# Router logits computed in four column tiles of the PE array and summed by a second matmul, with a wider one-hot matrix

A Trainium2 kernel in raw Bass, reviewed for correctness before it was run.

## The reference

~~~python
import jax, jax.numpy as jnp
from jax import lax
import numpy as np
D_MODEL = 1024
BATCH = 1
SEQ = 256
DEPTH = 1
DEC_BATCH = 8
DEC_SEQ = 16
PAST_LEN = 128
CHUNK = 64
D_RNN = D_MODEL
N_LRU_BLOCKS = 16
LRU_BLOCK = D_RNN // N_LRU_BLOCKS
CONV_WIDTH = 4
LRU_C = 8.0
MLP_CHUNK = 128
N_MLP_GROUPS = 4
MLP_GROUP_DIM = D_MODEL // 8
D_MLP = N_MLP_GROUPS * MLP_GROUP_DIM
SPLITS = (D_RNN, 2 * D_RNN, 2 * D_RNN + D_MLP, 2 * D_RNN + 2 * D_MLP, 2 * D_RNN + 2 * D_MLP + D_MODEL)
N_IN = 2 * D_RNN + 2 * D_MLP + 2 * D_MODEL
N_EXPERTS = 32
TOP_K = 4
D_EXPERT = D_MODEL
SWIGLU_LIMIT = 7.0
SWIGLU_ALPHA = 1.702
MOE_BLOCK = 128
RMS_EPS = 1e-6
LN_EPS = 1e-5
kernel_name = "hawk_gmlp_moe_streaming_step"
def rms_norm(x, g):
    xf = x.astype(jnp.float32)
    y = xf * lax.rsqrt(jnp.mean(xf * xf, axis=-1, keepdims=True) + RMS_EPS)
    return (y * g.astype(jnp.float32)).astype(x.dtype)
def layer_norm(x, g, b):
    xf = x.astype(jnp.float32)
    mu = jnp.mean(xf, axis=-1, keepdims=True)
    xc = xf - mu
    y = xc * lax.rsqrt(jnp.mean(xc * xc, axis=-1, keepdims=True) + LN_EPS)
    return (y * g.astype(jnp.float32) + b.astype(jnp.float32)).astype(x.dtype)
def causal_conv(xb, buf, conv_w, conv_b):
    S = xb.shape[1]
    xp = jnp.concatenate([buf.astype(xb.dtype), xb], axis=1)
    y = conv_b
    for k in range(CONV_WIDTH):
        y = y + xp[:, k:k + S] * conv_w[k]
    return y, xp[:, -(CONV_WIDTH - 1):]
def rg_lru(xc, h0, start, w_rg, b_rg, w_ig, b_ig, lru_lambda):
    B, S, _ = xc.shape
    xblk = xc.reshape(B, S, N_LRU_BLOCKS, LRU_BLOCK)
    r = jax.nn.sigmoid((jnp.einsum('bshi,hij->bshj', xblk, w_rg).reshape(B, S, D_RNN) + b_rg).astype(jnp.float32))
    i = jax.nn.sigmoid((jnp.einsum('bshi,hij->bshj', xblk, w_ig).reshape(B, S, D_RNN) + b_ig).astype(jnp.float32))
    log_a = -LRU_C * r * jax.nn.softplus(-lru_lambda.astype(jnp.float32))
    a = jnp.exp(log_a)
    mult = jnp.sqrt(jnp.maximum(1.0 - jnp.exp(2.0 * log_a), 0.0))
    pos = start + jnp.arange(S)
    mult = jnp.where((pos == 0)[None, :, None], 1.0, mult)
    bterm = mult * i * xc.astype(jnp.float32)
    bterm = bterm.at[:, 0].add(a[:, 0] * h0.astype(jnp.float32))
    def combine(left, right):
        a1, b1 = left
        a2, b2 = right
        return a1 * a2, a2 * b1 + b2
    _, h = lax.associative_scan(combine, (a, bterm), axis=1)
    return h, h[:, -1]
def chunk_spatial_mix(v, w_s, b_s):
    B, S = v.shape[0], v.shape[1]
    n_chunks = -(-S // MLP_CHUNK)
    pad = n_chunks * MLP_CHUNK - S
    vp = jnp.pad(v, ((0, 0), (0, pad), (0, 0), (0, 0)))
    vp = vp.reshape(B, n_chunks, MLP_CHUNK, N_MLP_GROUPS, MLP_GROUP_DIM)
    mask = jnp.tril(jnp.ones((MLP_CHUNK, MLP_CHUNK), dtype=bool))
    ws = jnp.where(mask[None], w_s, 0)
    out = jnp.einsum('gts,bcsgd->bctgd', ws, vp) + b_s.T[None, None, :, :, None]
    return out.reshape(B, n_chunks * MLP_CHUNK, N_MLP_GROUPS, MLP_GROUP_DIM)[:, :S]
def mixer(xn, conv_buf, h0, start, w_in, conv_w, conv_b, w_rg, b_rg, w_ig, b_ig, lru_lambda,
          ln_v_g, ln_v_b, w_s, b_s, w_proj_a, w_proj_b, w_out):
    B, S, _ = xn.shape
    z = xn @ w_in
    xa, ga, u, v, gate_a, gate_b = jnp.split(z, SPLITS, axis=-1)
    xc, new_buf = causal_conv(xa, conv_buf, conv_w, conv_b)
    h, h_last = rg_lru(xc, h0, start, w_rg, b_rg, w_ig, b_ig, lru_lambda)
    ya = (h * jax.nn.gelu(ga.astype(jnp.float32))).astype(xn.dtype) @ w_proj_a
    u = jax.nn.gelu(u)
    v = layer_norm(jax.nn.gelu(v), ln_v_g, ln_v_b)
    vmix = chunk_spatial_mix(v.reshape(B, S, N_MLP_GROUPS, MLP_GROUP_DIM), w_s, b_s).reshape(B, S, D_MLP)
    yb = (u * vmix) @ w_proj_b
    merged = jax.nn.sigmoid(gate_a) * ya + jax.nn.sigmoid(gate_b) * yb
    return merged @ w_out, new_buf, h_last, v
def moe(x2d, w_router, b_router, w_gate_up, b_gate_up, w_down, b_down):
    T, D = x2d.shape
    n_assign = T * TOP_K
    n_blocks = -(-(n_assign + N_EXPERTS * (MOE_BLOCK - 1)) // MOE_BLOCK)
    n_rows = n_blocks * MOE_BLOCK
    logits = (x2d @ w_router + b_router).astype(jnp.float32)
    top_logits, top_idx = lax.top_k(logits, TOP_K)
    gates = jax.nn.softmax(top_logits, axis=-1)
    flat_e = top_idx.reshape(-1).astype(jnp.int32)
    order = jnp.argsort(flat_e)
    sorted_e = flat_e[order]
    counts = jnp.bincount(flat_e, length=N_EXPERTS)
    padded = (counts + MOE_BLOCK - 1) // MOE_BLOCK * MOE_BLOCK
    grp_start = jnp.cumsum(counts) - counts
    pad_end = jnp.cumsum(padded)
    pad_start = pad_end - padded
    dest = pad_start[sorted_e] + jnp.arange(n_assign) - grp_start[sorted_e]
    row_tok = jnp.full((n_rows,), T, jnp.int32).at[dest].set((order // TOP_K).astype(jnp.int32))
    row_gate = jnp.zeros((n_rows,), jnp.float32).at[dest].set(gates.reshape(-1)[order])
    blk_exp = jnp.minimum(jnp.searchsorted(pad_end, jnp.arange(n_blocks) * MOE_BLOCK, side='right'), N_EXPERTS - 1)
    x_pad = jnp.concatenate([x2d, jnp.zeros((1, D), x2d.dtype)], axis=0)
    def expert_block(args):
        tok, e = args
        hb = x_pad[tok]
        gu = (hb @ w_gate_up[e] + b_gate_up[e]).astype(jnp.float32)
        gate, up = gu[:, :D_EXPERT], gu[:, D_EXPERT:]
        gate = jnp.minimum(gate, SWIGLU_LIMIT)
        up = jnp.clip(up, -SWIGLU_LIMIT, SWIGLU_LIMIT)
        act = (up + 1.0) * (gate * jax.nn.sigmoid(SWIGLU_ALPHA * gate))
        return (act.astype(x2d.dtype) @ w_down[e] + b_down[e]).astype(jnp.float32)
    outs = lax.map(expert_block, (row_tok.reshape(n_blocks, MOE_BLOCK), blk_exp))
    y = jnp.zeros((T + 1, D), jnp.float32).at[row_tok].add(outs.reshape(n_rows, D) * row_gate[:, None])
    return y[:T].astype(x2d.dtype)
def layer(x, conv_buf, h0, start, norm1_g, w_in, conv_w, conv_b, w_rg, b_rg, w_ig, b_ig, lru_lambda,
          ln_v_g, ln_v_b, w_s, b_s, w_proj_a, w_proj_b, w_out, norm2_g, w_router, b_router,
          w_gate_up, b_gate_up, w_down, b_down):
    B, S, D = x.shape
    mix, new_buf, h_last, v_rows = mixer(rms_norm(x, norm1_g), conv_buf, h0, start, w_in, conv_w, conv_b,
                                         w_rg, b_rg, w_ig, b_ig, lru_lambda, ln_v_g, ln_v_b, w_s, b_s,
                                         w_proj_a, w_proj_b, w_out)
    x = x + mix
    x = x + moe(rms_norm(x, norm2_g).reshape(B * S, D), w_router, b_router,
                w_gate_up, b_gate_up, w_down, b_down).reshape(B, S, D)
    return x, new_buf, h_last, v_rows
def setup_inputs(seed: int = 0) -> dict:
    key = jax.random.key(seed)
    ks = iter(jax.random.split(key, 40))
    def nrm(shape, scale):
        return jax.random.normal(next(ks), shape, jnp.float32) * scale
    u_a = jax.random.uniform(next(ks), (DEPTH, D_RNN), jnp.float32, minval=0.9, maxval=0.999)
    return {
        "x_prompt": nrm((BATCH, SEQ, D_MODEL), 1.0),
        "x_sample": nrm((DEC_BATCH, DEC_SEQ, D_MODEL), 1.0),
        "state_conv": nrm((DEPTH, DEC_BATCH, CONV_WIDTH - 1, D_RNN), 1.0),
        "state_h": nrm((DEPTH, DEC_BATCH, D_RNN), 0.5),
        "norm1_g": 1.0 + nrm((DEPTH, D_MODEL), 0.02),
        "w_in": nrm((DEPTH, D_MODEL, N_IN), D_MODEL ** -0.5),
        "conv_w": nrm((DEPTH, CONV_WIDTH, D_RNN), CONV_WIDTH ** -0.5),
        "conv_b": nrm((DEPTH, D_RNN), 0.01),
        "w_rg": nrm((DEPTH, N_LRU_BLOCKS, LRU_BLOCK, LRU_BLOCK), LRU_BLOCK ** -0.5),
        "b_rg": nrm((DEPTH, D_RNN), 0.01),
        "w_ig": nrm((DEPTH, N_LRU_BLOCKS, LRU_BLOCK, LRU_BLOCK), LRU_BLOCK ** -0.5),
        "b_ig": nrm((DEPTH, D_RNN), 0.01),
        "lru_lambda": jnp.log(u_a) - jnp.log1p(-u_a),
        "ln_v_g": 1.0 + nrm((DEPTH, D_MLP), 0.02),
        "ln_v_b": nrm((DEPTH, D_MLP), 0.01),
        "w_s": nrm((DEPTH, N_MLP_GROUPS, MLP_CHUNK, MLP_CHUNK), MLP_CHUNK ** -0.5),
        "b_s": 1.0 + nrm((DEPTH, N_MLP_GROUPS, MLP_CHUNK), 0.1),
        "w_proj_a": nrm((DEPTH, D_RNN, D_MODEL), D_RNN ** -0.5),
        "w_proj_b": nrm((DEPTH, D_MLP, D_MODEL), D_MLP ** -0.5),
        "w_out": nrm((DEPTH, D_MODEL, D_MODEL), D_MODEL ** -0.5),
        "norm2_g": 1.0 + nrm((DEPTH, D_MODEL), 0.02),
        "w_router": nrm((DEPTH, D_MODEL, N_EXPERTS), D_MODEL ** -0.5),
        "b_router": nrm((DEPTH, N_EXPERTS), 0.01),
        "w_gate_up": nrm((DEPTH, N_EXPERTS, D_MODEL, 2 * D_EXPERT), D_MODEL ** -0.5),
        "b_gate_up": nrm((DEPTH, N_EXPERTS, 2 * D_EXPERT), 0.01),
        "w_down": nrm((DEPTH, N_EXPERTS, D_EXPERT, D_MODEL), D_EXPERT ** -0.5),
        "b_down": nrm((DEPTH, N_EXPERTS, D_MODEL), 0.01),
        "final_norm_g": 1.0 + nrm((D_MODEL,), 0.02),
    }
def reference(x_prompt, x_sample, state_conv, state_h, norm1_g, w_in, conv_w, conv_b, w_rg, b_rg,
              w_ig, b_ig, lru_lambda, ln_v_g, ln_v_b, w_s, b_s, w_proj_a, w_proj_b, w_out, norm2_g,
              w_router, b_router, w_gate_up, b_gate_up, w_down, b_down, final_norm_g):
    yp, ys = x_prompt, x_sample
    conv_p, h_p, conv_s, h_s, v_s = [], [], [], [], []
    for l in range(DEPTH):
        lp = (norm1_g[l], w_in[l], conv_w[l], conv_b[l], w_rg[l], b_rg[l], w_ig[l], b_ig[l], lru_lambda[l],
              ln_v_g[l], ln_v_b[l], w_s[l], b_s[l], w_proj_a[l], w_proj_b[l], w_out[l], norm2_g[l],
              w_router[l], b_router[l], w_gate_up[l], b_gate_up[l], w_down[l], b_down[l])
        nb = yp.shape[0]
        yp, buf_p, hl_p, _ = layer(yp, jnp.zeros((nb, CONV_WIDTH - 1, D_RNN), yp.dtype),
                                   jnp.zeros((nb, D_RNN), jnp.float32), 0, *lp)
        conv_p.append(buf_p)
        h_p.append(hl_p)
        ys, buf_s, hl_s, v_rows = layer(ys, state_conv[l], state_h[l], PAST_LEN, *lp)
        conv_s.append(buf_s)
        h_s.append(hl_s)
        v_s.append(v_rows)
    y_prompt = rms_norm(yp, final_norm_g)
    y_sample = rms_norm(ys, final_norm_g)
    return (y_prompt, y_sample, jnp.stack(conv_p), jnp.stack(h_p), jnp.stack(conv_s), jnp.stack(h_s), jnp.stack(v_s))
_drawn_inputs = setup_inputs
def setup_inputs(seed=0):
    import zlib
    import numpy as np
    out = dict(_drawn_inputs(seed))
    spreads = {}
    factors = {'b_rg': 23.801,
     'b_ig': 15.854,
     'ln_v_g': 2.831,
     'ln_v_b': 4.607,
     'b_gate_up': 8.0,
     'b_down': 8.0,
     'final_norm_g': 9.685}
    for name, (base, spread) in spreads.items():
        noise = np.random.default_rng([zlib.crc32(name.encode()), seed]).standard_normal(out[name].shape)
        drawn = base * np.exp(spread * noise) if base else spread * noise
        out[name] = __import__('jax').numpy.asarray(drawn.astype(out[name].dtype))
    for name, factor in factors.items():
        out[name] = (out[name] * factor).astype(out[name].dtype)
    return out
~~~

## The kernel before

This version passed the check below.

Parts that the change does not touch are left out, as marked.

~~~python
from contextlib import ExitStack
import concourse.bass as bass
from concourse import mybir
ALU = mybir.AluOpType
ACT = mybir.ActivationFunctionType
F32 = mybir.dt.float32
F32R = mybir.dt.float32r
BF16 = mybir.dt.bfloat16
I32 = mybir.dt.int32
U32 = mybir.dt.uint32
AX_X = mybir.AxisListType.X
P = 128
D = 1024
CB = D // P
SEQ = 256
ST, SF = 8, 16
T = SEQ + ST * SF
TT = T // P
CW = 4
PADP = CW - 1 + SEQ
PADS = CW - 1 + SF
DM = 512
MG = DM // P
NE = 32
TOPK = 4
LIMIT, ALPHA = 7.0, 1.702
RMS_EPS, LN_EPS = 1e-6, 1e-5
KB = 4
UC = 512
MIX_RING = 2
RAW_RING = 4
MIX_SPLIT = 3
SPLIT_RING = 4
IN_CHUNKS = [5, 0, 1, 2, 3, 4, 6, 7, 8, 9]
NZ = len(IN_CHUNKS) - 1
Z_U = 2
PB_U = Z_U + 2 * NZ
PA_U = PB_U + 2
WO_U = PA_U + 4
MIX_U = WO_U + 4
EXP_U = 12
COMBINE_BANKS = ((2, 2), (1, 0), (0, 6))
GATHER_BANKS = (0, 2, 6, 0)
FAR = 1000.0
G1_R, CBIAS_R, BRG_R, BIG_R, LAM_R, CONVW_R = 0, 8, 16, 24, 32, 40
ROWS = CONVW_R + CW * CB
# ... lines 47 to 51 left out
):
    base = (nc.sbuf_base + 31) // 32 * 32
    with ExitStack() as ctx:
        def at(name, offset, shape, dt=F32):
            return nc.alloc_sbuf_tensor_at(name, shape, dt, offset=base + offset)
        def sem(name):
            return ctx.enter_context(nc.semaphore(name))
# ... lines 59 to 97 left out
        pick = at("pick", 184320, [P, TT, 2, P], F32R)
        pick_t = at("pick_t", 169984, [P, 2, T], F32R)
        wr = at("wr", 173056, [P, CB, NE])
        sel = at("sel", 174080, [2 * NE, P], F32R)
        post = at("post", 174592, [NE, T], F32R)
        xpad = at("xpad", 176128, [P, CB, PADP + ST * PADS])
        yb_h = at("yb_h", 176128, [P, MG, T], F32R)
        yb_l = at("yb_l", 182272, [P, MG, T], F32R)
        bias_raw = at("bias_raw", 176128, [2 * NE, 2 * D])
        xnt = at("xnt", 176128, [P, CB, T])
        u = at("u", 189440, [P, MG, T])
        v = at("v", 195584, [P, TT, DM])
        y = at("y", 189440, [P, TT, D])
        lruw = at("lruw", 201728, [P, 2, CB, P])
        n2b = at("n2b", 201728, [P, D])
        fnb = at("fnb", 65536, [P, D])
        rows = at("rows", 209920, [ROWS, P])
        ident = at("ident", 210432, [P, P])
        iota_s = at("iota_s", 209920, [P, P])
        cols = at("cols", 210944, [P, ROWS])
        tri = at("tri", 211232, [P, P], BF16)
        small = at("small", 211488, [P, 320])
        pos = at("pos", 100352, [P, TT, NE])
        gat = at("gat", 100736, [P, TT, NE])
        h0 = small[:, 0:64].rearrange("p (c b) -> p c b", b=ST)
        st8 = small[:, 64:128]
        pack = at("pack", 100352, [P, CB, 36])
        ones_b = at("ones_b", 101504, [P, P], BF16)
        onehot = at("onehot", 101760, [2 * NE, NE])
        cnt_i = at("cnt_i", 101888, [1, 1], I32)
        slot_p = at("slot_p", 101920, [P, 1])
        pos_e = at("pos_e", 102112, [P, TT, 2])
        gslot = at("gslot", 101952, [P, 1])
        brb = at("brb", 101984, [P, NE])
        lg = at("lg", 126976, [P, TT, NE])
        mx = at("mx", 127360, [P, TT, 8])
        ix = at("ix", 127456, [P, TT, 8], U32)
        ixf = at("ixf", 127552, [P, TT, 8])
        ex = at("ex", 127648, [P, TT, 8])
        oh = at("oh", 127744, [P, TT, TOPK, NE])
        mask = at("mask", 129280, [P, TT, NE], BF16)
        maskf = at("maskf", 129472, [P, TT, NE])
        gat_t = at("gat_t", 129856, [3 * NE, T], F32R)
        gat3 = at("gat3", 131424, [P, TT, 3, NE])
        cnt = at("cnt", 131392, [1, 8])
        xn2 = at("xn2", 139264, [P, TT, D])
        squares = at("squares", 184320, [P, D])
        squares3 = at("squares3", 143360, [P, D])
        lam8 = small[:, 128:152]
        bn = small[:, 152:170].rearrange("p (t k) -> p t k", k=6)
        bnm = small[:, 170:176].rearrange("p (t k) -> p t k", k=2)
        rt = small[:, 192:256]
        ps = ctx.enter_context(nc.psum_tensor("ps", [P, 8, 512], F32))
        x_loaded, rows_loaded = [sem(f"x_loaded{t}") for t in range(TT)], sem("rows_loaded")
        lruw_loaded, ws_loaded, ln_loaded = sem("lruw_loaded"), sem("ws_loaded"), sem("ln_loaded")
        late_loaded, y_loaded, bias_loaded = sem("late_loaded"), sem("y_loaded"), sem("bias_loaded")
        fnb_loaded = sem("fnb_loaded")
        mix_landed = [sem(f"mix_landed{i}") for i in range(MIX_RING)]
        exp_landed = [sem(f"exp_landed{i}") for i in range(RAW_RING)]
        high_done, low_done, unit_used = sem("high_done"), sem("low_done"), sem("unit_used")
        const_ready, pool_step, dve_step = sem("const_ready"), sem("pool_step"), sem("dve_step")
        zeroed = sem("zeroed")
        squared, rstd_in, rstd_out, xs_ready = sem("squared"), sem("rstd_in"), sem("rstd_out"), sem("xs_ready")
        rows_turned, rows_copied, xs_turned, xn_high, xn_ready = (
            sem("rows_turned"), sem("rows_copied"), sem("xs_turned"), sem("xn_high"), sem("xn_ready"))
        lam_in, lam_exp, lam_ln_in, lam_ln, lam_ready = (
            sem("lam_in"), sem("lam_exp"), sem("lam_ln_in"), sem("lam_ln"), sem("lam_ready"))
        z_ready, z_evac, conv_done = sem("z_ready"), sem("z_evac"), sem("conv_done")
        gates_mm, gates_read, decay_ready, mult_in, mult_ready, lru_ready, scanned = (
            sem("gates_mm"), sem("gates_read"), sem("decay_ready"), sem("mult_in"), sem("mult_ready"),
            sem("lru_ready"), sem("scanned"))
        vmix_read = sem("vmix_read")
        v_mm, v_read, ln_in, ln_out, v_ready = sem("v_mm"), sem("v_read"), sem("ln_in"), sem("ln_out"), sem("v_ready")
        ws_turned, ws_ready, vmix_mm, yb_ready = sem("ws_turned"), sem("ws_ready"), sem("vmix_mm"), sem("yb_ready")
        pb_mm, pb_read, pa_mm, mrg_ready, wo_mm, y_ready = (
            sem("pb_mm"), sem("pb_read"), sem("pa_mm"), sem("mrg_ready"), sem("wo_mm"), sem("y_ready"))
        st_packed, st_turned, st_ready = sem("st_packed"), sem("st_turned"), sem("st_ready")
        sq2, r2_in, r2_out, xn2_ready, xn2_turned, xnt_ready, xn2_high = (
            sem("sq2"), sem("r2_in"), sem("r2_out"), sem("xn2_ready"), sem("xn2_turned"), sem("xnt_ready"),
            sem("xn2_high"))
        logits_mm, top_ready, top_exp, mask_ready, pos_mm, pos_ready, post_mm, route_ready = (
            sem("logits_mm"), sem("top_ready"), sem("top_exp"), sem("mask_ready"), sem("pos_mm"),
            sem("pos_ready"), sem("post_mm"), sem("route_ready"))
        zeros_ready = sem("zeros_ready")
        gat_ready, bd_mm = sem("gat_ready"), sem("bd_mm")
        ranks_ready, column_ready = sem("ranks_ready"), sem("column_ready")
        ranks_seen, column_seen = sem("ranks_seen"), sem("column_seen")
        pick_ready, pick_used, sel_ready, sel_used = (
            sem("pick_ready"), sem("pick_used"), sem("sel_ready"), sem("sel_used"))
        gathered, xt_ready, xt_low_ready, out_high, out_ready, pick_t_ready, combined, y_added = (
            sem("gathered"), sem("xt_ready"), sem("xt_low_ready"), sem("out_high"), sem("out_ready"), sem("pick_t_ready"),
            sem("combined"), sem("y_added"))
        clipped, up_clipped, silu_done, act_ready, act_turned, at_high, at_ready, gslot_ready = (
            sem("clipped"), sem("up_clipped"), sem("silu_done"), sem("act_ready"), sem("act_turned"), sem("at_high"),
            sem("at_ready"), sem("gslot_ready"))
        xn2_low, r3_mean = sem("xn2_low"), sem("r3_mean")
        sq3, r3_in, r3_out, out_final, stored = sem("sq3"), sem("r3_in"), sem("r3_out"), sem("out_final"), sem("stored")
        def halves(w):
            return w.rearrange("o (h j p) n -> (o h) p j n", j=KB, p=P)
        win, wpa, wpb, wout = halves(w_in), halves(w_proj_a), halves(w_proj_b), halves(w_out)
        wgu = w_gate_up.rearrange("o e (h j p) n -> (o e) h p j n", j=KB, p=P)
        wdn = w_down.rearrange("o e (h j p) n -> (o e) h p j n", j=KB, p=P)
        def mix_unit(n):
            if n < PB_U:
                c = IN_CHUNKS[n // 2]
                return win[n % 2][:, :, c * UC:(c + 1) * UC]
            if n < PA_U:
                c = n - PB_U
                return wpb[0][:, :, c * UC:(c + 1) * UC]
            w, m = (wpa, n - PA_U) if n < WO_U else (wout, n - WO_U)
            return w[m % 2][:, :, m // 2 * UC:(m // 2 + 1) * UC]
        def exp_unit(e, m):
            if m < 8:
                c = (0, 2, 1, 3)[m // 2]
                w, half = wgu, m % 2
            else:
                c, half, w = m % 2, (m - 8) // 2, wdn
            return w[bass.ds(e, 1), half, :, :, c * UC:(c + 1) * UC].rearrange("o p j n -> (o p) j n")
        def wait_part(eng, ready, parts, k, i, unit):
            if i < parts - 1:
# ... lines 218 to 223 left out
        def _(sp):
# ... lines 225 to 266 left out
            sp.wait_ge(low_done, rounds * (NE * EXP_U) + MIX_U)
            sp.dma_start(fnb[:], final_norm_g.rearrange("(o d) -> o d", o=1).broadcast_to([P, D])).then_inc(fnb_loaded, 16)
            sp.wait_ge(out_final, TT)
            sp.dma_start(y_prompt.rearrange("o (t p) d -> p (o t) d", p=P), y[:, 0:2, :]).then_inc(stored, 16)
# ... lines 271 to 273 left out
        def _(pool):
# ... lines 275 to 279 left out
            link(pool.memset(ident[:], 0.0))
            pool.affine_select(out=ident[:], in_=ident[:], compare_op=ALU.not_equal, fill=1.0, base=0,
                               pattern=[[-1, P]], channel_multiplier=1).then_inc(const_ready, 1)
            pool.memset(lruw[:], 0.0).then_inc(zeroed, 1)
            pool.memset(ws_raw[:, 1], 0.0).then_inc(zeroed, 1)
            pool.memset(xpad[:, :, 0:CW - 1], 0.0).then_inc(const_ready, 1)
            pool.wait_ge(zeroed, 2)
            pool.dma_start(ws_raw[:, 0], w_s.rearrange("o g t s -> t (o g) s")).then_inc(ws_loaded, 16)
            for b in range(ST):
                pool.dma_start(ws_raw[b * SF:(b + 1) * SF, 1, :, b * SF:(b + 1) * SF],
                               w_s[:, :, 0:SF, 0:SF].rearrange("o g t s -> t (o g) s")).then_inc(ws_loaded, 16)
            for k, w in enumerate((w_rg, w_ig)):
                for q in range(2):
                    pool.dma_start(lruw[64 * q:64 * q + 64, k, :, 64 * q:64 * q + 64],
                                   w.rearrange("o (c q) i j -> q i (o c) j", q=2)[q]).then_inc(lruw_loaded, 16)
            pool.dma_start(lng[:], ln_v_g.broadcast_to([P, DM])).then_inc(ln_loaded, 16)
            pool.dma_start(lnb[:], ln_v_b.broadcast_to([P, DM])).then_inc(ln_loaded, 16)
            pool.dma_start(bsb[:], b_s.broadcast_to([P, MG, P])).then_inc(ln_loaded, 16)
            link(pool.memset(tri[:], 1.0))
            link(pool.affine_select(out=tri[:], in_=tri[:], compare_op=ALU.is_gt, fill=0.0, base=0,
                                    pattern=[[1, P]], channel_multiplier=-1))
            link(pool.memset(ones_b[:], 1.0))
            for k in range(2):
                pool.wait_ge(ws_ready, k + 1)
                pool.affine_select(out=wst[:, k], in_=wst[:, k], compare_op=ALU.is_ge, fill=0.0, base=0,
                                   pattern=[[0, MG], [1, P]], channel_multiplier=-1).then_inc(const_ready, 1)
            pool.wait_ge(rows_copied, 1)
            link(pool.iota(iota_s[:], pattern=[[1, P]], base=0, channel_multiplier=0, allow_small_or_imprecise_dtypes=True))
            link(pool.iota(slot_p[:], pattern=[[0, 1]], base=0, channel_multiplier=1, allow_small_or_imprecise_dtypes=True))
            link(pool.memset(onehot[:], 0.0))
            link(pool.affine_select(out=onehot[:], in_=onehot[:], compare_op=ALU.not_equal, fill=1.0, base=0,
                                    pattern=[[-1, NE]], channel_multiplier=1))
            pool.affine_select(out=onehot[:], in_=onehot[:], compare_op=ALU.not_equal, fill=1.0, base=-NE,
                               pattern=[[-1, NE]], channel_multiplier=1).then_inc(const_ready, 1)
            pool.dma_start(brb[:], b_router.broadcast_to([P, NE])).then_inc(late_loaded, 16)
            pool.wait_ge(gates_mm, 4)
            pool.dma_start(n2b[:], norm2_g.broadcast_to([P, D])).then_inc(late_loaded, 16)
            pool.wait_ge(unit_used, PA_U)
            for k in range(2):
                pool.dma_start(bias_raw[k * NE:(k + 1) * NE, :], b_gate_up.rearrange("o e n -> (o e) n")).then_inc(bias_loaded, 16)
            pool.wait_ge(mrg_ready, CB)
            pool.dma_start(wr[:], w_router.rearrange("o (c p) e -> p (o c) e", p=P)).then_inc(late_loaded, 16)
            for k in range(3):
                pool.dma_start(bdn[k * NE:(k + 1) * NE, :], b_down.rearrange("o e n -> (o e) n")).then_inc(late_loaded, 16)
            pool.wait_ge(gat_ready, 1)
            pool.wait_ge(const_ready, 5)
            def next_ranks(r):
                pool.wait_ge(sel_used, r * NE + 1)
                pool.sem_inc(ranks_seen, 1)
                pool.tensor_scalar(pos[:], pos[:], -float(P), None, ALU.add)
                pool.tensor_scalar(post[:], post[:].bitcast(F32), -float(P), None, ALU.add).then_inc(ranks_ready, 1)
                pool.wait_ge(ranks_ready, r)
                pool.sem_inc(ranks_seen, 1)
            def pair(p_, g):
                pool.wait_ge(pick_used, p_ * 2 + 1)
                pool.tensor_copy(pos_e[:], pos[:, :, bass.ds(g * 2, 2)]).then_inc(column_ready, 1)
                pool.wait_ge(column_ready, p_ + 1)
                pool.sem_inc(column_seen, 1)
                for t in range(TT):
                    for x in range(2):
                        i_ = pool.tensor_scalar(pick[:, t, x, :], iota_s[:], pos_e[:, t, x:x + 1], None, ALU.is_equal)
                i_.then_inc(pick_ready, 1)
                for x in range(2):
                    pool.wait_ge(sel_used, p_ * 2 + (x + 1))
                    pool.tensor_copy(sel[:], onehot[:, bass.ds(g * 2 + x, 1)].broadcast_to([2 * NE, P])).then_inc(sel_ready, 1)
            with pool.Fori(0, NE // 2) as g:
                pair(g, g)
            rounds = pool.value_load(cnt_i[0:1, 0:1], min_val=1, max_val=TT)
            with pool.Fori(1, TT) as r:
                with pool.If(r < rounds):
                    next_ranks(r)
                    with pool.Fori(0, NE // 2) as g:
                        pair(r * (NE // 2) + g, g)
                pool.nop()
        @block.scalar
        def _(act):
            def high(n):
                act.wait_ge(mix_landed[n % MIX_RING], 16 * (n // MIX_RING + 1))
                if n >= MIX_SPLIT:
                    act.wait_ge(unit_used, n - MIX_SPLIT + 1)
                act.activation(split_h[:, n % MIX_SPLIT], raw[:, n % MIX_RING], ACT.Copy).then_inc(high_done, 1)
            act.preload_act_table(ACT.Sqrt)
            for t in range(TT):
                act.wait_ge(x_loaded[t], 16)
                act.activation(xs[:, t, :], x_in[:, t, :], ACT.Square, accum_out=st8[:, t:t + 1]).then_inc(squared, 1)
            act.wait_ge(rstd_in, 1)
            act.activation(st8[:, 8:8 + TT], st8[:, 4:4 + TT], ACT.Sqrt).then_inc(rstd_out, 1)
            high(0)
            act.wait_ge(rows_copied, 1)
            for c in range(CB):
                act.wait_ge(xs_turned, c + 1)
                act.activation(act_h[:, c, :], ps[:, c, 0:T], ACT.Identity, scale=cols[:, G1_R + c:G1_R + c + 1]).then_inc(xn_high, 1)
            high(1)
# ... lines 373 to 420 left out
                high(Z_U + 2 * c + 3)
                evacuate(c)
                high(Z_U + 2 * c + 4)
                if c in (5, 6):
                    sigmoids(c - 5)
                    decays(c - 5)
            for n in range(PB_U + 3, MIX_U):
                high(n)
            act.preload_act_table(ACT.Sqrt)
            for k in range(2):
                for t in range(TT):
                    n = TT * k + t
                    act.wait_ge(y_ready, n + 1)
                    if n >= 2:
                        act.wait_ge(sq2, n - 1)
                    act.activation(squares[:, UC * (n % 2):UC * (n % 2) + UC], y[:, t, UC * k:UC * k + UC], ACT.Square,
                                   accum_out=rt[:, 48 + n:49 + n]).then_inc(sq2, 1)
            act.wait_ge(r2_in, 1)
            act.activation(rt[:, 8:8 + TT], rt[:, 4:4 + TT], ACT.Sqrt).then_inc(r2_out, 1)
            act.preload_act_table(ACT.Exp)
            for t in range(TT):
                act.wait_ge(xn2_ready, t + 1)
                act.activation(xn_h[:, t, :], xn2[:, t, :], ACT.Copy).then_inc(xn2_high, 1)
            for t in range(TT):
                for half in range(2):
                    act.wait_ge(xn2_turned, 2 * t + half + 1)
                    act.activation(xnt[:, 4 * half:4 * half + 4, t * P:(t + 1) * P],
                                   ps[:, 2 * t + half, :].rearrange("p (c t) -> p c t", t=P), ACT.Copy).then_inc(xnt_ready, 1)
            act.wait_ge(top_ready, 1)
            for t in range(TT):
                i_ = act.activation(ex[:, t, 0:TOPK], mx[:, t, 0:TOPK], ACT.Exp, bias=rt[:, 16 + t:17 + t], accum_out=rt[:, 20 + t:21 + t])
            i_.then_inc(top_exp, 1)
            act.preload_act_table(ACT.Silu)
            act.activation(gslot[:], slot_p[:], ACT.Copy, scale=0.0).then_inc(gslot_ready, 1)
            def out_high_part(it, x):
                act.wait_ge(zeros_ready, 1)
                act.wait_ge(unit_used, it * EXP_U + MIX_U)
                act.wait_ge(gslot_ready, it + 1)
                act.activation(out_h[x][:], ps[:, 4:6, :].rearrange("p a b -> p (a b)"), ACT.Copy, scale=gslot[:, 0:1]).then_inc(out_high, 1)
            def expert(p_, x):
                it = p_ * 2 + x
                def high(m):
                    act.wait_ge(exp_landed[m % RAW_RING], it * (16 * EXP_U // RAW_RING) + 16 * (m // RAW_RING + 1))
                    act.wait_ge(unit_used, it * EXP_U + (MIX_U + m - SPLIT_RING + 1))
                    act.activation(split_h[:, m % SPLIT_RING], raw[:, m % RAW_RING], ACT.Copy).then_inc(high_done, 1)
                def silu(j):
                    act.wait_ge(clipped, it * 2 + (j + 1))
                    act.activation(sil[:], g1[:], ACT.Silu, scale=ALPHA).then_inc(silu_done, 1)
                def turned_high(j):
                    act.wait_ge(act_turned, it * 2 + (j + 1))
                    act.activation(at_h[:, 4 * j:4 * j + 4, :].rearrange("p c s -> p (c s)"), ps[:, 6 + j, :], ACT.Copy).then_inc(at_high, 1)
                for m in range(3):
                    high(m)
                if x == 0:
                    for k in range(2):
                        act.wait_ge(gathered, p_ * 4 + (k + 1))
                        act.activation(xt_h[:, 4 * k:4 * k + 4].rearrange("p c x s -> p (c x s)"),
                                       ps[:, 2 * k:2 * k + 2, :].rearrange("p a b -> p (a b)"), ACT.Copy).then_inc(xt_ready, 1)
                    high(3)
                out_high_part(it, 1 - x)
# ... lines 481 to 491 left out
                act.wait_ge(pick_used, it + 2)
                act.activation(gslot[:], ps[:, 3, 0:1], ACT.Copy, scale=1.0 / ALPHA).then_inc(gslot_ready, 1)
            with act.Fori(0, NE // 2) as g:
                for x in range(2):
# ... lines 496 to 513 left out
        def _(dve):
# ... lines 515 to 619 left out
            dve.wait_ge(ln_loaded, 48)
            link(dve.tensor_tensor(v[:], v[:], lng[:].unsqueeze(1).broadcast_to([P, TT, DM]), ALU.mult))
            dve.tensor_tensor(v[:], v[:], lnb[:].unsqueeze(1).broadcast_to([P, TT, DM]), ALU.add).then_inc(v_ready, 1)
            def gate_mix():
                for g in range(MG):
                    dve.wait_ge(vmix_mm, g + 1)
                    s_p = tmp[:, g, :]
                    dve.tensor_tensor(s_p[:, 0:SEQ].rearrange("p (n t) -> p n t", t=P), ps[:, 4 + g, 0:SEQ].rearrange("p (n t) -> p n t", t=P),
                                      bsb[:, g, :].unsqueeze(1).broadcast_to([P, 2, P]), ALU.add)
                    i_ = dve.tensor_tensor(s_p[:, SEQ:T].rearrange("p (b s) -> p b s", s=SF), ps[:, 4 + g, SEQ:T].rearrange("p (b s) -> p b s", s=SF),
                                           bsb[:, g, 0:SF].unsqueeze(1).broadcast_to([P, ST, SF]), ALU.add)
                i_.then_inc(vmix_read, 1)
                dve.wait_ge(vmix_read, 1)
# ... lines 633 to 678 left out
            dve.tensor_tensor(bias_hl[NE:2 * NE, :], bias_raw[NE:2 * NE, :], bias_hl[NE:2 * NE, :].bitcast(F32), ALU.subtract)
            dve.wait_ge(y_loaded, 48)
            for k in range(2):
                for t in range(TT):
                    wait_part(dve, wo_mm, TT, k, t, WO_U + 2 * k + 1)
                    dve.tensor_tensor(y[:, t, UC * k:UC * k + UC], y[:, t, UC * k:UC * k + UC], ps[:, 4 * (1 - k) + t, :],
                                      ALU.add).then_inc(y_ready, 1)
                if k == 0:
                    for q in range(2):
                        dve.wait_ge(st_turned, q + 1)
                        i_ = dve.tensor_copy(state_out[:, 512 * q:512 * q + 512], ps[0:36, 4 * q + 3, :])
                    i_.then_inc(st_ready, 1)
                    dve.wait_ge(late_loaded, 6 * 16)
                    link(dve.tensor_copy(bdn_hl[:], bdn[:]))
                    link(dve.tensor_tensor(bdn_hl[NE:2 * NE, :], bdn[NE:2 * NE, :], bdn_hl[NE:2 * NE, :].bitcast(F32), ALU.subtract))
            dve.wait_ge(sq2, 2 * TT)
            link(dve.tensor_tensor(rt[:, 0:TT], rt[:, 48:48 + TT], rt[:, 48 + TT:48 + 2 * TT], ALU.add))
            link(dve.tensor_scalar(rt[:, 4:4 + TT], rt[:, 0:TT], 1.0 / D, RMS_EPS, ALU.mult, ALU.add))
            dve.reciprocal(rt[:, 4:4 + TT], rt[:, 4:4 + TT]).then_inc(r2_in, 1)
            dve.wait_ge(r2_out, 1)
            for t in range(TT):
                dve.scalar_tensor_tensor(out=xn2[:, t, :], in0=y[:, t, :], scalar=rt[:, 8 + t:9 + t], in1=n2b[:],
                                         op0=ALU.mult, op1=ALU.mult).then_inc(xn2_ready, 1)
            for t in range(TT):
                dve.wait_ge(xn2_high, t + 1)
                i_ = dve.tensor_tensor(xn_l[:, t, :], xn2[:, t, :], xn_h[:, t, :].bitcast(F32), ALU.subtract)
            i_.then_inc(xn2_low, 1)
            dve.wait_ge(logits_mm, 1)
            link(dve.tensor_tensor(lg[:], ps[:, 6, 0:TT * NE].rearrange("p (t e) -> p t e", e=NE),
                                   brb[:].unsqueeze(1).broadcast_to([P, TT, NE]), ALU.add))
            for t in range(TT):
                i_ = dve.max(mx[:, t, :], lg[:, t, :])
            link(i_)
            dve.tensor_scalar(rt[:, 16:16 + TT], mx[:, :, 0], -1.0, None, ALU.mult).then_inc(top_ready, 1)
            for t in range(TT):
                i_ = dve.max_index(ix[:, t, :], mx[:, t, :], lg[:, t, :])
            link(i_)
            link(dve.tensor_copy(ixf[:], ix[:]))
            for t in range(TT):
                i_ = dve.tensor_tensor(oh[:, t], iota_s[:, 0:NE].unsqueeze(1).broadcast_to([P, TOPK, NE]),
                                       ixf[:, t, 0:TOPK].unsqueeze(2).broadcast_to([P, TOPK, NE]), ALU.is_equal)
            link(i_)
            link(dve.tensor_reduce(maskf[:], oh[:].rearrange("p t k e -> p t e k"), AX_X, ALU.add))
            dve.tensor_copy(mask[:], maskf[:]).then_inc(mask_ready, 1)
            dve.wait_ge(top_exp, 1)
            link(dve.reciprocal(rt[:, 24:24 + TT], rt[:, 20:20 + TT]))
            link(dve.tensor_tensor(ex[:, :, 0:TOPK], ex[:, :, 0:TOPK], rt[:, 24:24 + TT].unsqueeze(2).broadcast_to([P, TT, TOPK]), ALU.mult))
            link(dve.tensor_tensor(oh[:], oh[:], ex[:, :, 0:TOPK].unsqueeze(3).broadcast_to([P, TT, TOPK, NE]), ALU.mult))
            link(dve.tensor_reduce(gat[:], oh[:].rearrange("p t k e -> p t e k"), AX_X, ALU.add))
            link(dve.tensor_copy(gat3[:], gat[:].unsqueeze(2).broadcast_to([P, TT, 3, NE])))
            link(dve.tensor_scalar(maskf[:], maskf[:], FAR, -FAR, ALU.mult, ALU.add))
            dve.wait_ge(pos_mm, 1)
            dve.tensor_tensor(pos[:], maskf[:], ps[:, 7, 0:TT * NE].rearrange("p (t e) -> p t e", e=NE), ALU.add).then_inc(pos_ready, 1)
            dve.wait_ge(post_mm, 1)
            dve.tensor_copy(post[:], ps[0:NE, 5, 0:T])
            link(dve.tensor_copy(gat_t[:], ps[0:3 * NE, 4, 0:T]))
            dve.tensor_tensor(gat_t[2 * NE:3 * NE, :], ps[2 * NE:3 * NE, 4, 0:T], gat_t[2 * NE:3 * NE, :].bitcast(F32),
# ... lines 736 to 835 left out
        def _(pe):
# ... lines 837 to 898 left out
            def lru_gates(hf):
                for k in range(2):
# ... lines 901 to 906 left out
                    for b in range(4):
                        i_ = pe.matmul(ps[:, 4 * (1 - k) + b, 0:T], lruw[:, k, 4 * hf + b, :], xc[:, 4 * hf + b, :], start=True, stop=True)
                    i_.then_inc(gates_mm, 1)
            pe.wait_ge(conv_done, 1)
# ... lines 911 to 915 left out
            for g in range(MG):
                for t in range(TT):
                    i_ = pe.matmul(ps[:, 4 + g, t * P:(t + 1) * P], v[:, t, g * P:(g + 1) * P], wst[:, t // 2, g, :], start=True, stop=True)
                i_.then_inc(vmix_mm, 1)
            z_chunk(6, 0, 12 + Z_U, lambda b: pe.wait_ge(gates_read, 2))
# ... lines 921 to 924 left out
            for k in range(2):
                pe.wait_ge(low_done, PB_U + k + 1)
                pe.wait_ge(z_evac, 4 * (9 + k))
                channel_unit((PB_U + k) % MIX_SPLIT, 0, 4 * (1 - k), (yb_h, yb_l), True, True, pb_mm)
            for k in range(2):
                for h in range(2):
# ... lines 931 to 935 left out
            for k in range(2):
                for h in range(2):
                    n = WO_U + 2 * k + h
                    pe.wait_ge(low_done, n + 1)
                    pe.wait_ge(mrg_ready, 4 * (h + 1))
                    for t in range(TT):
                        for j in range(KB):
                            ts_ = slice(t * P, (t + 1) * P)
                            i_ = three(ps[:, 4 * (1 - k) + t, :], mrg_h[:, KB * h + j, ts_], mrg_l[:, KB * h + j, ts_],
                                       split_h[:, n % MIX_SPLIT, j, :], split_l[:, n % MIX_SPLIT, j, :],
                                       h == 0 and j == 0, h == 1 and j == KB - 1)
                        if t == TT - 1:
                            i_.then_inc(unit_used, 1)
                        elif h:
                            i_.then_inc(wo_mm, 1)
                if k == 0:
                    pe.wait_ge(st_packed, 2)
                    for c in range(CB):
                        i_ = pe.transpose(ps[0:36, 4 * (c // 4) + 3, (c % 4) * P:(c % 4 + 1) * P], pack[:, c, :], ident[:])
                        if c % 4 == 3:
                            i_.then_inc(st_turned, 1)
            pe.wait_ge(y_ready, 2 * TT)
            for t in range(TT):
                pe.wait_ge(xn2_ready, t + 1)
                for c in range(CB):
                    i_ = pe.transpose(ps[:, 2 * t + c // 4, (c % 4) * P:(c % 4 + 1) * P], xn2[:, t, c * P:(c + 1) * P], ident[:])
                    if c % 4 == 3:
                        i_.then_inc(xn2_turned, 1)
            for t in range(TT):
                pe.wait_ge(xnt_ready, 2 * (t + 1))
                for c in range(CB):
                    i_ = pe.matmul(ps[:, 6, t * NE:(t + 1) * NE], xnt[:, c, t * P:(t + 1) * P], wr[:, c, :], start=c == 0, stop=c == CB - 1)
            i_.then_inc(logits_mm, 1)
            pe.wait_ge(mask_ready, 1)
            pe.wait_ge(st_ready, 1)
            for t in range(TT):
                for s_ in range(t + 1):
                    pe.matmul(ps[:, 7, t * NE:(t + 1) * NE], tri[:] if s_ == t else ones_b[:], mask[:, s_, :], start=s_ == 0, stop=s_ == t)
            for t in range(TT):
                i_ = pe.matmul(ps[:, 7, TT * NE:(TT + 1) * NE], ones_b[:], mask[:, t, :], start=t == 0, stop=t == TT - 1)
            i_.then_inc(pos_mm, 1)
            pe.wait_ge(pos_ready, 1)
            for t in range(TT):
                j_ = pe.transpose(ps[0:NE, 5, t * P:(t + 1) * P], pos[:, t, :], ident[:])
                if t < 2:
                    j_.then_inc((pick_used, sel_used)[t], 1)
                i_ = pe.transpose(ps[0:3 * NE, 4, t * P:(t + 1) * P], gat3[:, t].rearrange("p k e -> p (k e)"), ident[:])
            i_.then_inc(post_mm, 1)
            pe.wait_ge(gat_ready, 1)
            for t in range(TT):
                for k in range(2):
                    i_ = pe.matmul(ps[:, 2 * t + k, :], gat_t[:, t * P:(t + 1) * P], bdn_hl[:, UC * k:UC * k + UC], start=True, stop=True)
                i_.then_inc(bd_mm, 1)
            pe.wait_ge(route_ready, 1)
            pe.wait_ge(pick_t_ready, 1)
            pe.wait_ge(xn2_high, TT)
            pe.wait_ge(xn2_low, 1)
            pe.matmul(ps[:, 4, :], pick_t[:, 1, 0:P], xn_h[:, 0, 0:UC], start=True, stop=True)
            pe.matmul(ps[:, 5, :], pick_t[:, 1, 0:P], xn_h[:, 0, 0:UC], start=True, stop=True).then_inc(zeros_ready, 1)
            def combine(t, bank, x, start, stop):
                for k in range(2):
# ... lines 997 to 1014 left out
            def expert(p_, x, e):
# ... lines 1016 to 1025 left out
                def linear(m, bank, bias_col):
                    if x == 0 and m == 0:
                        pe.wait_ge(xt_ready, p_ * 2 + 2)
                    pe.matmul(ps[:, bank, :], sel[:], bias_hl[:, bias_col:bias_col + UC], start=True, stop=False)
                    if x == 0 and m == 0:
                        pe.wait_ge(xt_low_ready, p_ * 2 + 1)
                    unit(m, bank, xt_h[:, :, x], xt_l[:, :, x], False, False)
                    if x == 0 and m == 0:
                        pe.wait_ge(xt_low_ready, p_ * 2 + 2)
                    unit(m + 1, bank, xt_h[:, :, x], xt_l[:, :, x], False, True)
                def turn(j):
                    pe.wait_ge(act_ready, it * 2 + (j + 1))
# ... lines 1038 to 1042 left out
                else:
# ... lines 1044 to 1046 left out
                    for t, bank in COMBINE_BANKS[::-1]:
                        combine(t, bank, 1, True, False)
                    pe.wait_ge(out_ready, p_ * 2 + 2)
                    for t, bank in COMBINE_BANKS:
                        combine(t, bank, 0, False, True).then_inc(combined, 1)
                    pe.wait_ge(y_added, p_ * TT + 1)
                pe.wait_ge(sel_ready, it + 1)
                linear(0, 2, 0)
                linear(2, 3, D)
# ... lines 1056 to 1061 left out
                linear(6, 1, D + UC)
                pe.matmul(ps[:, 2, 0:T], sel[0:NE, :], post[:], start=True, stop=True).then_inc(sel_used, 1)
                for t in range(TT):
                    i_ = pe.matmul(ps[:, 3, 0:1], pick[:, t, x, :].bitcast(F32), gat[:, t, bass.ds(e, 1)], start=t == 0, stop=t == TT - 1)
                i_.then_inc(pick_used, 1)
                pe.wait_ge(at_ready, it * 2 + 1)
                unit(8, 4, at_h, at_l, True, False)
                unit(9, 5, at_h, at_l, True, False, lambda: turn(1))
                pe.wait_ge(at_ready, it * 2 + 2)
                unit(10, 4, at_h, at_l, False, True)
                unit(11, 5, at_h, at_l, False, True)
            with pe.Fori(0, NE // 2) as g:
                for x in range(2):
# ... lines 1075 to 1085 left out
            for t, bank in COMBINE_BANKS:
                combine(t, bank, 1, True, True).then_inc(combined, 1)
_INS = ['x_prompt', 'x_sample', 'state_conv', 'state_h', 'norm1_g', 'w_in', 'conv_w', 'conv_b', 'w_rg', 'b_rg',
        'w_ig', 'b_ig', 'lru_lambda', 'ln_v_g', 'ln_v_b', 'w_s', 'b_s', 'w_proj_a', 'w_proj_b', 'w_out', 'norm2_g',
        'w_router', 'b_router', 'w_gate_up', 'b_gate_up', 'w_down', 'b_down', 'final_norm_g']
_OUTS = [((1, SEQ, D), 'float32'), ((ST, SF, D), 'float32'), ((1, 1, CW - 1, D), 'float32'), ((1, 1, D), 'float32'),
         ((1, ST, CW - 1, D), 'float32'), ((1, ST, D), 'float32'), ((1, ST, SF, DM), 'float32')]
def kernel(**inputs):
# ... lines 1094 to 1099 left out
    for name in _INS:
        a = _np.ascontiguousarray(inputs[name])
        arrays[f"in_{name}_dram"] = a
        args.append(nc.dram_tensor(f"in_{name}_dram", a.shape, _mybir.dt.from_np(a.dtype), kind="ExternalInput").ap())
    for i, (shape, dtype) in enumerate(_OUTS):
        dt = _mybir.dt.from_np(_np.dtype(dtype))
        args.append(nc.dram_tensor(f"out_{i}_dram", shape, dt, kind="ExternalOutput").ap())
# ... lines 1107 to 1110 left out
~~~

## The change

The router matmul gives only 32 output columns, so the change makes `wr` the stationary operand and streams all 384 tokens. The eight channel blocks go to four 32-partition column tiles of bank 6, two blocks to each tile. The scalar engine copies the four partial sums to `logits_q`. Three short matmuls against `onehot`, now four stacked 32×32 identities, then sum the quarters and return the logits token-major in bank 7.

~~~diff
--- before.py
+++ after.py
@@ -122,14 +122,15 @@
         h0 = small[:, 0:64].rearrange("p (c b) -> p c b", b=ST)
         st8 = small[:, 64:128]
         pack = at("pack", 100352, [P, CB, 36])
         ones_b = at("ones_b", 101504, [P, P], BF16)
-        onehot = at("onehot", 101760, [2 * NE, NE])
+        onehot = at("onehot", 101760, [P, NE])
         cnt_i = at("cnt_i", 101888, [1, 1], I32)
         slot_p = at("slot_p", 101920, [P, 1])
         pos_e = at("pos_e", 102112, [P, TT, 2])
         gslot = at("gslot", 101952, [P, 1])
         brb = at("brb", 101984, [P, NE])
+        logits_q = at("logits_q", 133120, [P, T])
         lg = at("lg", 126976, [P, TT, NE])
         mx = at("mx", 127360, [P, TT, 8])
         ix = at("ix", 127456, [P, TT, 8], U32)
         ixf = at("ixf", 127552, [P, TT, 8])
@@ -178,8 +179,9 @@
         logits_mm, top_ready, top_exp, mask_ready, pos_mm, pos_ready, post_mm, route_ready = (
             sem("logits_mm"), sem("top_ready"), sem("top_exp"), sem("mask_ready"), sem("pos_mm"),
             sem("pos_ready"), sem("post_mm"), sem("route_ready"))
         zeros_ready = sem("zeros_ready")
+        quarters_mm, quarters_ready = sem("quarters_mm"), sem("quarters_ready")
         gat_ready, bd_mm = sem("gat_ready"), sem("bd_mm")
         ranks_ready, column_ready = sem("ranks_ready"), sem("column_ready")
         ranks_seen, column_seen = sem("ranks_seen"), sem("column_seen")
         pick_ready, pick_used, sel_ready, sel_used = (
@@ -308,9 +310,13 @@
             link(pool.iota(slot_p[:], pattern=[[0, 1]], base=0, channel_multiplier=1, allow_small_or_imprecise_dtypes=True))
             link(pool.memset(onehot[:], 0.0))
             link(pool.affine_select(out=onehot[:], in_=onehot[:], compare_op=ALU.not_equal, fill=1.0, base=0,
                                     pattern=[[-1, NE]], channel_multiplier=1))
-            pool.affine_select(out=onehot[:], in_=onehot[:], compare_op=ALU.not_equal, fill=1.0, base=-NE,
+            link(pool.affine_select(out=onehot[:], in_=onehot[:], compare_op=ALU.not_equal, fill=1.0, base=-NE,
+                                    pattern=[[-1, NE]], channel_multiplier=1))
+            link(pool.affine_select(out=onehot[:], in_=onehot[:], compare_op=ALU.not_equal, fill=1.0, base=-2 * NE,
+                                    pattern=[[-1, NE]], channel_multiplier=1))
+            pool.affine_select(out=onehot[:], in_=onehot[:], compare_op=ALU.not_equal, fill=1.0, base=-3 * NE,
                                pattern=[[-1, NE]], channel_multiplier=1).then_inc(const_ready, 1)
             pool.dma_start(brb[:], b_router.broadcast_to([P, NE])).then_inc(late_loaded, 16)
             pool.wait_ge(gates_mm, 4)
             pool.dma_start(n2b[:], norm2_g.broadcast_to([P, D])).then_inc(late_loaded, 16)
@@ -340,9 +346,9 @@
                         i_ = pool.tensor_scalar(pick[:, t, x, :], iota_s[:], pos_e[:, t, x:x + 1], None, ALU.is_equal)
                 i_.then_inc(pick_ready, 1)
                 for x in range(2):
                     pool.wait_ge(sel_used, p_ * 2 + (x + 1))
-                    pool.tensor_copy(sel[:], onehot[:, bass.ds(g * 2 + x, 1)].broadcast_to([2 * NE, P])).then_inc(sel_ready, 1)
+                    pool.tensor_copy(sel[:], onehot[0:2 * NE, bass.ds(g * 2 + x, 1)].broadcast_to([2 * NE, P])).then_inc(sel_ready, 1)
             with pool.Fori(0, NE // 2) as g:
                 pair(g, g)
             rounds = pool.value_load(cnt_i[0:1, 0:1], min_val=1, max_val=TT)
             with pool.Fori(1, TT) as r:
@@ -445,8 +451,10 @@
                 for half in range(2):
                     act.wait_ge(xn2_turned, 2 * t + half + 1)
                     act.activation(xnt[:, 4 * half:4 * half + 4, t * P:(t + 1) * P],
                                    ps[:, 2 * t + half, :].rearrange("p (c t) -> p c t", t=P), ACT.Copy).then_inc(xnt_ready, 1)
+            act.wait_ge(quarters_mm, 1)
+            act.activation(logits_q[:], ps[:, 6, 0:T], ACT.Copy).then_inc(quarters_ready, 1)
             act.wait_ge(top_ready, 1)
             for t in range(TT):
                 i_ = act.activation(ex[:, t, 0:TOPK], mx[:, t, 0:TOPK], ACT.Exp, bias=rt[:, 16 + t:17 + t], accum_out=rt[:, 20 + t:21 + t])
             i_.then_inc(top_exp, 1)
@@ -703,9 +711,9 @@
                 dve.wait_ge(xn2_high, t + 1)
                 i_ = dve.tensor_tensor(xn_l[:, t, :], xn2[:, t, :], xn_h[:, t, :].bitcast(F32), ALU.subtract)
             i_.then_inc(xn2_low, 1)
             dve.wait_ge(logits_mm, 1)
-            link(dve.tensor_tensor(lg[:], ps[:, 6, 0:TT * NE].rearrange("p (t e) -> p t e", e=NE),
+            link(dve.tensor_tensor(lg[:], ps[:, 7, 0:TT * NE].rearrange("p (t e) -> p t e", e=NE),
                                    brb[:].unsqueeze(1).broadcast_to([P, TT, NE]), ALU.add))
             for t in range(TT):
                 i_ = dve.max(mx[:, t, :], lg[:, t, :])
             link(i_)
@@ -960,12 +968,16 @@
                 for c in range(CB):
                     i_ = pe.transpose(ps[:, 2 * t + c // 4, (c % 4) * P:(c % 4 + 1) * P], xn2[:, t, c * P:(c + 1) * P], ident[:])
                     if c % 4 == 3:
                         i_.then_inc(xn2_turned, 1)
-            for t in range(TT):
-                pe.wait_ge(xnt_ready, 2 * (t + 1))
-                for c in range(CB):
-                    i_ = pe.matmul(ps[:, 6, t * NE:(t + 1) * NE], xnt[:, c, t * P:(t + 1) * P], wr[:, c, :], start=c == 0, stop=c == CB - 1)
+            pe.wait_ge(xnt_ready, 2 * TT)
+            for c in range(CB):
+                q = NE * (c % 4)
+                i_ = pe.matmul(ps[q:q + NE, 6, 0:T], wr[:, c, :], xnt[:, c, :], start=c < 4, stop=c >= 4)
+            i_.then_inc(quarters_mm, 1)
+            pe.wait_ge(quarters_ready, 1)
+            for t in range(TT):
+                i_ = pe.matmul(ps[:, 7, t * NE:(t + 1) * NE], logits_q[:, t * P:(t + 1) * P], onehot[:], start=True, stop=True)
             i_.then_inc(logits_mm, 1)
             pe.wait_ge(mask_ready, 1)
             pe.wait_ge(st_ready, 1)
             for t in range(TT):
~~~

## The check

The check is the build for the chip, then a run in the instruction-level simulator with its race detector on. The run must end, and the outputs must be finite and agree with the reference within bounds. The ways it can end:

A. it passes
B. a data race: two accesses to the same memory (SBUF, PSUM or DRAM) that nothing orders, a PSUM bank conflict among them
C. a semaphore race: a wait that different increments can meet, or an increment or clear that is not ordered with a wait and can change what the wait sees
D. deadlock or hang: instructions wait on each other for ever, whether the build finds the cycle, the simulator stops, or the run times out
E. NaN or inf turns up in an output or on the way
F. wrong values: finite, but they differ from the reference by more than the check allows
G. a read of memory that was never written or still holds another tile's data, or an access out of bounds
H. the build refuses the kernel: no space, an operand or instruction that the hardware rules do not allow, or a check of the builder such as low-precision accumulation
I. the chip stops the program with an error

## The review, before the run

**Ordering of `onehot` (least trusted).** Before the change only Pool read `onehot`, in the `sel` copy, behind `pool.wait_ge(const_ready, 5)`. Now PE reads it as the moving operand: `pe.matmul(ps[:, 7, ...], logits_q[...], onehot[:], ...)`.

Completion of the last `affine_select` (base `-3 * NE`) is published only by `.then_inc(const_ready, 1)`. That is the fifth increment, after ident, xpad and two for wst. PE's new waits are `xnt_ready` and `quarters_ready`, and both come from ACT.

The indirect paths were followed:
- PE inherits DVE's `late_loaded` wait of 6*16 through `y_ready`. Those DMAs are issued by Pool after the selects.
- `iota_s`, `slot_p`, the memset and the first three selects are wrapped in `link`, which appears to wait for completion. They therefore precede the `brb` DMA.
- The last select is not linked. No visible Pool wait covers it before the `brb`, `n2b`, bias, `wr` and `bdn` DMAs. The `const_ready` wait comes only after `gat_ready`, which is later than the logits.
- A wait of 4 for `wst` would not cover the fifth increment.

Issue order from Pool does not prove completion. The kernel itself treats it that way: `pool.wait_ge(zeroed, 2)` stands between memsets and DMAs on the same queue. The write is finished long before the read in time, so values would be right, but no edge is visible. An unseen `const_ready >= 5` wait on PE, DVE or ACT would close this. None stands near the routing reads of `iota_s` or `slot_p`.

**`onehot` contents.** The predicate is p − e + base, with bases 0, −32, −64 and −96. This sets p mod 32 == e on 128 partitions. Bytes per partition stay at 128 (101760 to 101888), ending where `cnt_i` begins. The `sel` copy is sliced to `0:2 * NE`, so its shape is unchanged.

**`logits_q` placement.** It holds 384 × 4 = 1536 bytes, 133120 to 134656. `gat3` ends at 132576 and `xn2` begins at 139264. The visible buffers are clear. Some allocations are not shown, so a small risk remains.

**Bank 6.** The `y_ready` wait of 6 retires DVE's reads of the output projection. The xn2 transposes use banks 0–5. ACT reads after `quarters_mm`, and PE continues after `quarters_ready`. Safe.

**Accumulation.** Blocks c and c+4 share a quadrant: `start` is set for c < 4 and `stop` for c ≥ 4. The Trainium skill's "PSUM — Partial Sum Buffer" page says `first_mm` clears only the written quadrants of the bank. Four open groups in four quadrants are therefore independent.

**Tile position.** Outputs start at 0, 32, 64 and 96 with M=32. The skill's "TensorE: Matmul & The Clock Gate" page lists all four as column tiles. Operands are plain fp32 with N=384, within one bank. A builder rule about 96 or about open groups is a modest risk.

**Bank 7.** Logits now land there before the `st_ready` wait, and the state transposes used it earlier. DVE's `state_out` copies precede the k=1 additions that bring `y_ready` to 6, so PE is already ordered after them. The position matmuls reuse the bank after `mask_ready`, which follows the linked read into `lg`. Safe.

**Counts and deadlock.** `xnt_ready` reaches 6 = 2*TT. `quarters_mm`, `quarters_ready` and `logits_mm` each get one increment and one wait of 1. ACT's copy precedes its `top_ready` wait, so the chain PE → ACT → PE → DVE → ACT has no cycle.

**Uninitialised reads.** All 128 partitions × 384 columns of bank 6 are written before the copy.

**`wr` load.** It is covered through DVE's `late_loaded` wait and `y_ready`, as before.

**Numerics.** All operands are fp32. Only the summation order changes, plus a multiplication by 0 or 1. A top-k flip needs a near tie.

Chances: A 37%, B 47%, C 1%, D 1%, E 1%, F 4%, G 2%, H 6%, I 1%.

Forecast: B.

## The result

The version failed with a data race.

~~~text
RaceCondition: Single-core race (core 0)
READ(onehot_116) without proper synchronization with prior op WRITE(onehot_116) which is Pool instruction #38, but this READ is only synchronized with Pool instructions through #37.
Prior Instruction I-731 :  PL TensorScalarAffineSelect out=[dt.float32@onehot_116_set:[[32, 128], [1, 32]]] in=[R[Pool_val_1065353216_732], dt.float32@onehot_116_set:[[32, 128], [1, 32]]] base=-96 pattern=[[-1, 32]] channel_multiplier=1 compare_op=AluOpType.not_equal fill_value=nan  update:S[const_ready]++1
Current Instruction I-3874 :  PE Matmult wait:S[quarters_ready]>=1 out=[dt.float32@ps_set+3584:[[4096, 128], [1, 32]]] in=[dt.float32@onehot_116_set:[[32, 128], [1, 32]], dt.float32@logits_q_122_set:[[384, 128], [1, 128]]] start_tensor_calc=True stop_tensor_calc=True tile_size=(128, 128) tile_position=(0, 0) 
~~~

## The repair

A later version passed the same check. Against the failing version:

~~~diff
--- before.py
+++ after.py
@@ -969,18 +969,19 @@
                     i_ = pe.transpose(ps[:, 2 * t + c // 4, (c % 4) * P:(c % 4 + 1) * P], xn2[:, t, c * P:(c + 1) * P], ident[:])
                     if c % 4 == 3:
                         i_.then_inc(xn2_turned, 1)
             pe.wait_ge(xnt_ready, 2 * TT)
             for c in range(CB):
                 q = NE * (c % 4)
                 i_ = pe.matmul(ps[q:q + NE, 6, 0:T], wr[:, c, :], xnt[:, c, :], start=c < 4, stop=c >= 4)
             i_.then_inc(quarters_mm, 1)
             pe.wait_ge(quarters_ready, 1)
+            pe.wait_ge(const_ready, 5)
             for t in range(TT):
                 i_ = pe.matmul(ps[:, 7, t * NE:(t + 1) * NE], logits_q[:, t * P:(t + 1) * P], onehot[:], start=True, stop=True)
             i_.then_inc(logits_mm, 1)
             pe.wait_ge(mask_ready, 1)
             pe.wait_ge(st_ready, 1)
             for t in range(TT):
                 for s_ in range(t + 1):
                     pe.matmul(ps[:, 7, t * NE:(t + 1) * NE], tri[:] if s_ == t else ones_b[:], mask[:, s_, :], start=s_ == 0, stop=s_ == t)
             for t in range(TT):
~~~

## Why

**The fault.** The change gives `onehot` a second reader on another engine. Pool builds the matrix, and its last step is the `affine_select` with `base=-3 * NE`, whose completion is published only by `.then_inc(const_ready, 1)`. PE then reads the matrix as the moving operand of `pe.matmul(ps[:, 7, t * NE:(t + 1) * NE], logits_q[:, t * P:(t + 1) * P], onehot[:], start=True, stop=True)`. The wait before it is `pe.wait_ge(quarters_ready, 1)`, which shows that ACT has written `logits_q` and says nothing of that select.

**How the message comes about.** The prior instruction is named with `base=-96`, which is `-3 * NE`, and with `update:S[const_ready]++1`. It is Pool instruction #38. The current instruction is the PE matmul with `wait:S[quarters_ready]>=1`, writing at offset 3584, which is 7 × 512 elements, so bank 7. The tool says PE is synchronised with Pool through #37. The first Pool instruction not covered is #38, the last write of `onehot`.

The partial coverage fits the code. The memset and the first three selects are wrapped in `link(...)`. Pool then issues the `brb` load and later loads counted in `late_loaded`. DVE waits with `dve.wait_ge(late_loaded, 6 * 16)` between its two column halves of `y`, and PE reaches DVE's progress through `pe.wait_ge(y_ready, 2 * TT)`.

Whatever Pool had waited for before issuing those loads is thereby known to PE. The unlinked select is not among it, because Pool issues the loads without waiting for that select. This chain is the likely source of the #37. The body of `link` is left out and the tool does not print its path, so the chain is an inference.

**Why the earlier version passed.** There the last select (`base=-NE`) was also unlinked and also raised `const_ready`. The visible reader was Pool's `sel` copy, which comes after `pool.wait_ge(const_ready, 5)`. That wait orders Pool with itself and comes after `gat_ready`, later than the logits. It cannot serve PE's new read.

**The repair.** The only line added is `pe.wait_ge(const_ready, 5)`, placed before the loop of three matmuls, so it covers all three. Five increments of `const_ready` are printed: `ident`, the `xpad` memset, the two `wst` selects in `for k in range(2)`, and the last `onehot` select. If no omitted line raises it, a value of 5 needs every one of them, whichever order they land in.

The wait closes no cycle in the printed code. Before the last select, Pool waits on `zeroed`, `ws_ready` and `rows_copied`, with the waits inside `link` besides, and none of the printed waits depends on the logits.

This is a cure: the wait is a real completion edge from writer to reader. It does not hide the access from the checker. The column tiles, the bank 7 output, `logits_q`, the other semaphores and the four selects stay as they were, and the repaired version passes with them.

**What is not settled.** The run stopped at the race, so it does not show what values the failing version would have given.

## On a chip

The skill page "GPSIMD Engine Reference" says a Pool instruction's completion gates whatever waits on its semaphore and does not hold back the next Pool instruction. The select is issued long before the logits, so a stale read is improbable. If it happened, rows 96 to 127 of `onehot` could still be zero and channel blocks 3 and 7 would drop out of the router logits; this rests on the code and was not run.

## The review in hindsight

The forecast was right and named the exact pair. The deciding step was to follow the visible indirect paths from Pool to PE and stop at the one `onehot` write that none covers: "The last select is not linked." The review also saw why the earlier selects were covered, which matches the tool's split between #37 and #38. It did not let the long distance in time stand in for an edge: "Issue order from Pool does not prove completion." Its caveat about an unseen `const_ready >= 5` wait named the very wait that the repair adds. The other places it judged sound or low in risk (bank 6 quadrants, bank 7 reuse, `logits_q` placement, accumulation) stand in the repaired version, which passes.

## What to carry to other kernels

When a constant built by one engine gains a reader on another engine, find the semaphore raised by its last write and look for a wait on that semaphore in the new reader's own stream, or in a chain that reaches it. A wait held by the old reader does not by itself cover the new one. Check the last instruction of a build sequence by itself: earlier steps may be covered by waits between them while the final one is published by a different semaphore. A write issued long before a read on another engine is still a race to the checker if no wait connects the two.
